# A change to a kernel

A Trainium2 kernel in Tile. Each change is traced through the code before it is run; then its result is given, and at the end why.

## The inputs

From the reference program:

~~~python
D_MODEL = 1024
BATCH = 1
SEQ = 256
DEPTH = 2
GRID_W = 64
CTX_LEN = 256
EPS = 1e-6
N_HEADS = 8
N_KV_HEADS = 2
HEAD_DIM = 64
GQA_GROUP = N_HEADS // N_KV_HEADS
WINDOW = 128
BLOCK = 128
ROPE_BASE = 10000.0
Q_DIM = N_HEADS * HEAD_DIM
KV_DIM = N_KV_HEADS * HEAD_DIM
FNET_GROUPS = 4
FNET_GROUP_DIM = 128
FNET_WIDTH = FNET_GROUPS * FNET_GROUP_DIM
CONV_DIM = 512
CONV_K = 3
N_BRANCH = 3
Q_OFF = 0
K_OFF = Q_OFF + Q_DIM
V_OFF = K_OFF + KV_DIM
F_OFF = V_OFF + KV_DIM
CX_OFF = F_OFF + FNET_WIDTH
CB_OFF = CX_OFF + CONV_DIM
CC_OFF = CB_OFF + CONV_DIM
GATE_OFF = CC_OFF + CONV_DIM
IN_DIM = GATE_OFF + N_BRANCH * D_MODEL
D_FF = 2816
N_EXPERTS = 8
TOP_K = 2
D_EXPERT = 3584
N_DENSE = (DEPTH + 1) // 2
N_MOE = DEPTH // 2
kernel_name = "hybrid_gated_parallel_dit_block"
_drawn_inputs = setup_inputs
def setup_inputs(seed: int = 0) -> dict:
    key = jax.random.key(seed)
    ks = jax.random.split(key, 32)
    D = D_MODEL
    nrm = lambda k, shape, s: jax.random.normal(k, shape, jnp.float32) * s
    gain = lambda k: 1.0 + nrm(k, (DEPTH, D), 0.05)
    return {
        "x": nrm(ks[0], (BATCH, SEQ, D), 1.0),
        "c": nrm(ks[1], (BATCH, D), 1.0),
        "ctx": nrm(ks[2], (BATCH, CTX_LEN, D), 1.0),
        "c_ctx": nrm(ks[3], (D,), 1.0),
        "w_mod": nrm(ks[4], (DEPTH, D, 6 * D), 0.5 * D ** -0.5),
        "b_mod": nrm(ks[5], (DEPTH, 6 * D), 0.02),
        "g_pre_mix": gain(ks[6]),
        "g_post_mix": gain(ks[7]),
        "g_pre_ffn": gain(ks[8]),
        "g_post_ffn": gain(ks[9]),
        "w_in": nrm(ks[10], (DEPTH, D, IN_DIM), D ** -0.5),
        "attn_sink": nrm(ks[11], (DEPTH, N_HEADS), 0.5),
        "w_conv": nrm(ks[12], (DEPTH, CONV_K, CONV_DIM), CONV_K ** -0.5),
        "w_attn_o": nrm(ks[13], (DEPTH, Q_DIM, D), Q_DIM ** -0.5),
        "w_fnet": nrm(ks[14], (DEPTH, FNET_WIDTH, D), FNET_WIDTH ** -0.5),
        "w_conv_out": nrm(ks[15], (DEPTH, CONV_DIM, D), CONV_DIM ** -0.5),
        "w_o": nrm(ks[16], (DEPTH, D, D), D ** -0.5),
        "w_ff_gate": nrm(ks[17], (N_DENSE, D, D_FF), D ** -0.5),
        "w_ff_up": nrm(ks[18], (N_DENSE, D, D_FF), D ** -0.5),
        "w_ff_down": nrm(ks[19], (N_DENSE, D_FF, D), D_FF ** -0.5),
        "w_router": nrm(ks[20], (N_MOE, D, N_EXPERTS), D ** -0.5),
        "b_router": nrm(ks[21], (N_MOE, N_EXPERTS), 0.01),
        "w_exp_gate": nrm(ks[22], (N_MOE, N_EXPERTS, D, D_EXPERT), D ** -0.5),
        "w_exp_up": nrm(ks[23], (N_MOE, N_EXPERTS, D, D_EXPERT), D ** -0.5),
        "w_exp_down": nrm(ks[24], (N_MOE, N_EXPERTS, D_EXPERT, D), D_EXPERT ** -0.5),
    }
def setup_inputs(seed=0):
    import zlib
    import numpy as np
    out = dict(_drawn_inputs(seed))
    spreads = {}
    factors = {'attn_sink': 26.134, 'b_router': 4.465}
    for name, (base, spread) in spreads.items():
        noise = np.random.default_rng([zlib.crc32(name.encode()), seed]).standard_normal(out[name].shape)
        drawn = base * np.exp(spread * noise) if base else spread * noise
        out[name] = __import__('jax').numpy.asarray(drawn.astype(out[name].dtype))
    for name, factor in factors.items():
        out[name] = (out[name] * factor).astype(out[name].dtype)
    return out
~~~

## The kernel

This version passes the check below. Parts that the changes do not touch are left out, as marked.

~~~python
from contextlib import ExitStack
from collections import deque
import concourse.bass as bass
import concourse.tile as tile
from concourse import mybir
from concourse._compat import with_exitstack
F32 = mybir.dt.float32
F32R = mybir.dt.float32r
BF16 = mybir.dt.bfloat16
I32 = mybir.dt.int32
AF = mybir.ActivationFunctionType
OP = mybir.AluOpType
AX = mybir.AxisListType
D = 1024
KD = 8
EPS = 1e-6
NE = 8
DFF = 2816
NFF = DFF // 128
DEX = 3584
NJ = DEX // 512
CAP = 128
Z_Q, Z_K, Z_V, Z_F, Z_CX, Z_CB, Z_CC, Z_G = 0, 4, 5, 6, 10, 14, 18, 22
FF_PARTS = (8, 8, 6)
SM = {}
_off = 0
for _n, _w in (("cc", 16), ("bmod", 96), ("g", 64), ("wconv", 24), ("sink", 16), ("brt", 8), ("wr", 64), ("erev", 8)):
    SM[_n] = (_off, _off + _w)
    _off += _w
SM_W = _off
AHEAD = 3
class Stream:
    def __init__(self, nc, raws, hl_pool, shape, ahead):
        self.nc = nc
        self.raws = raws
        self.hl_pool = hl_pool
        self.shape = shape
        self.ahead = ahead
        self.items = []
        self.raw = {}
        self.hl = deque()
        self.i_dma = 0
        self.i_do = 0
        self.spare = []
    def add(self, ap, fn=None):
        self.items.append((ap, fn))
    def loads(self):
        while self.i_dma < len(self.items) and len(self.raw) < len(self.raws):
            pool = self.raws[self.i_dma % len(self.raws)]
            t = pool.tile(self.shape, F32, name="raw", tag="raw")
            self.nc.sync.dma_start(out=t, in_=self.items[self.i_dma][0])
            self.raw[self.i_dma] = t
            self.i_dma += 1
    def split(self, t):
        pool = (self.spare.pop(0) if self.spare else None) or self.hl_pool
        h = pool.tile(self.shape, F32R, name="wh", tag="wh")
        l = pool.tile(self.shape, F32R, name="wl", tag="wl")
        self.nc.scalar.copy(h, t)
        self.nc.vector.tensor_sub(l, t, h)
        return h, l
    def one(self):
        fn = self.items[self.i_do][1]
        t = self.raw.pop(self.i_do)
        self.i_do += 1
        if fn is None:
            self.hl.append(self.split(t))
        else:
            fn(t)
        self.loads()
        return fn is None
    def pump(self, n=None):
        n = self.ahead if n is None else n
        self.loads()
        while len(self.hl) < n and self.i_do < len(self.items):
            self.one()
    def next(self):
        if not self.hl:
            self.pump(1)
        u = self.hl.popleft()
        self.pump()
        return u
def together(*gens):
    gens = list(gens)
    while gens:
        for g in list(gens):
            if next(g, None) is None:
                gens.remove(g)
def run(gen):
    for _ in gen:
        pass
@with_exitstack
def hybrid_kernel(ctx: ExitStack, tc: tile.TileContext, a: dict, out: bass.AP):
    nc = tc.nc
    PSUM = bass.MemoryType.PSUM
    def pool(name, bufs=1, side=None, space=None):
        kw = {"side": side} if side else {}
        if space is not None:
            kw["space"] = space
        return tc.tile_pool(name=name, bufs=bufs, **kw)
    cst = ctx.enter_context(pool("cst"))
    dense = ExitStack()
    hp = dense.enter_context(pool("hp"))
    mp = dense.enter_context(pool("mp"))
    ps_a = ctx.enter_context(pool("ps_a", 4, space=PSUM))
    ps_d = ctx.enter_context(pool("ps_d", 2, space=PSUM))
    ps_t = ctx.enter_context(pool("ps_t", 2, space=PSUM))
    ctx.enter_context(tc.manual_schedule())
    def bank(kind="a"):
        p = {"a": ps_a, "d": ps_d, "t": ps_t}[kind]
        return p.tile([128, 512], F32, name="bk" + kind, tag="bk" + kind)
    sm = cst.tile([128, SM_W], F32)
    nc.sync.dma_start(out=sm, in_=a["small"])
    ident = cst.tile([128, 128], F32)
    nc.sync.dma_start(out=ident, in_=a["ident"])
    x0s = ctx.enter_context(ExitStack())
    def smv(nm_, pat=None, **kw):
        v = sm[:, SM[nm_][0]:SM[nm_][1]]
        return v.rearrange(pat, **kw) if pat else v
    bmod = smv("bmod", "p (l v k) -> p l v k", l=2, v=6)
    gcol = smv("g", "p (n l k) -> p n l k", n=4, l=2)
    wconv = smv("wconv", "p (l c j) -> p l c j", l=2, c=4)
    sink = smv("sink", "p (l h) -> p l h", l=2)
    ones = cst.tile([128, 128], F32)
    nc.vector.memset(ones, 1.0)
    sil = cst.tile([128, KD, 2], F32)
    nc.scalar.activation(out=sil, in_=smv("cc", "p (k s) -> p k s", s=2), func=AF.Silu)
    silr = mp.tile([128, 2, D], F32, name="silr")
    for s, nm in enumerate(("c", "cctx")):
        src = a[nm]
        nc.gpsimd.dma_start(out=silr[:, s], in_=bass.AP(tensor=src.tensor, offset=src.offset, ap=[[0, 128], [1, D]]))
    nc.scalar.activation(out=silr, in_=silr, func=AF.Silu)
    junk = mp.tile([128, D], F32, name="junk")
    modc = [cst.tile([128, 6, 2, KD], F32, name=f"modc{l}") for l in range(2)]
    Scol = {}
    Hcol = {}
    GG = {}
    for l, w in ((0, 1), (0, 2), (1, 1), (1, 2)):
        Scol[l, w] = modc[l][:, 1 if w == 1 else 4]
        Hcol[l, w] = modc[l][:, 0 if w == 1 else 3]
    late = [None]
    def mod_finish(l, v, ns, ks, src=None):
        d = modc[l][:, v, :ns, ks]
        n = ks.stop - ks.start
        nc.vector.tensor_add(d, d if src is None else src, bmod[:, l, v, None, ks].to_broadcast([128, ns, n]))
        gi = {1: 0, 2: 1, 4: 2, 5: 3}.get(v)
        if gi is not None:
            g = gcol[:, gi, l, None, ks].to_broadcast([128, ns, n])
            if v in (1, 4):
                nc.vector.scalar_tensor_tensor(d, d, 1.0, g, op0=OP.add, op1=OP.mult)
            else:
                nc.vector.tensor_mul(d, d, g)
    def mod_unit(l, v, m, ns, form):
        def go(t):
            for s in range(ns):
                nc.vector.scalar_tensor_tensor(junk, t, 1.0, silr[:, s], op0=OP.mult, op1=OP.mult,
                                               accum_out=modc[l][:, v, s, m:m + 1])
            if m == 7:
                mod_finish(l, v, ns, slice(0, 8))
                if form != "col":
                    mod_rows(l, v, ns, form)
        return go
    def mod_rows(l, v, ns, name):
        GG[l, v] = (mp if l == 0 else late[0]).tile([128, ns, D], F32, name=name, tag=name)
        def diag(s, c):
            dg = mp.tile([128, 4, 128], F32, name="dg", tag="dg")
            for j in range(4):
                k = 4 * c + j
                nc.scalar.activation(out=dg[:, j], in_=ident, func=AF.Copy, scale=modc[l][:, v, s, k:k + 1])
            def mm():
                p = bank("t")
                nc.tensor.matmul(p, lhsT=ones, rhs=dg.rearrange("p j c -> p (j c)"), start=True, stop=True)
                evac(GG[l, v][:, s, c * 512:c * 512 + 512], p)
            defer(1, mm)
        for i, (s, c) in enumerate([(s, c) for s in range(ns) for c in range(2)]):
            defer(1 + 2 * i, lambda s=s, c=c: diag(s, c))
    pend = []
    def defer(n, fn):
        pend.append([n, fn])
    def tick():
        due = []
        for e in pend:
            e[0] -= 1
            if e[0] <= 0:
                due.append(e)
        for e in due:
            pend.remove(e)
            e[1]()
    def flush():
        while pend:
            tick()
    flip = [0]
    def evac(o, i):
        flip[0] ^= 1
        if flip[0]:
            nc.scalar.copy(o, i)
        else:
            nc.vector.tensor_copy(o, i)
    def split_act(hd, ld, src):
        nc.scalar.copy(hd, src)
        nc.vector.tensor_sub(ld, src, hd)
    def rinv_of(sp, ss):
        r = sp.tile([128, 1], F32, name="rinv", tag="rinv", bufs=4)
        nc.vector.tensor_scalar(r, ss, 1.0 / D, EPS, op0=OP.mult, op1=OP.add)
        nc.scalar.activation(out=r, in_=r, func=AF.Sqrt)
        nc.vector.reciprocal(r, r)
        return r
    def pre_norm(sp, xt, keep=None):
        xn = sp.tile([128, D], F32, name="xn", tag="xn", bufs=2)
        ss = sp.tile([128, 1], F32, name="ss", tag="ss", bufs=4)
        nc.scalar.activation(out=xn, in_=xt, func=AF.Square, accum_out=ss)
        yield 1
        r = rinv_of(sp, ss)
        yield 1
        nc.scalar.activation(out=xn, in_=xt, func=AF.Copy, scale=r[:, 0:1])
        if keep is not None:
            keep.append(xn)
        yield 1
    def to_fm(sp, xn, t, S, Hc, hH, hL):
        s = t // 2
        y = sp.tile([128, KD, 128], F32, name="yfm", tag="yfm")
        ps = []
        for c in range(2):
            p = bank("t")
            for j in range(4):
                k = c * 4 + j
                nc.tensor.transpose(p[:, j * 128:(j + 1) * 128], xn[:, k * 128:(k + 1) * 128], ident)
            ps.append(p)
        yield 1
        for j in range(4):
            for c in range(2):
                k = c * 4 + j
                pj = ps[c][:, j * 128:(j + 1) * 128]
                if c == 0:
                    nc.vector.tensor_scalar(y[:, k], pj, S[:, s, k:k + 1], Hc[:, s, k:k + 1], op0=OP.mult, op1=OP.add)
                else:
                    nc.scalar.activation(out=y[:, k], in_=pj, func=AF.Identity, scale=S[:, s, k:k + 1],
                                         bias=Hc[:, s, k:k + 1])
            if j == 1:
                yield 1
        yield 1
        tok = slice(t * 128, t * 128 + 128)
        nc.scalar.copy(hH[:, :, tok], y)
        yield 1
        nc.vector.tensor_sub(hL[:, :, tok], y, hH[:, :, tok])
        yield 1
    def post_norm(sp, p0, p1, xt, gg):
        jk = sp.tile([128, 512], F32, name="upd", tag="upd")
        ss = sp.tile([128, 2], F32, name="ss2", tag="ss2", bufs=4)
        nc.scalar.activation(out=jk, in_=p0, func=AF.Square, accum_out=ss[:, 0:1])
        nc.scalar.activation(out=jk, in_=p1, func=AF.Square, accum_out=ss[:, 1:2])
        yield 1
        s1 = sp.tile([128, 1], F32, name="ss", tag="ss", bufs=4)
        nc.vector.tensor_add(s1, ss[:, 0:1], ss[:, 1:2])
        r = rinv_of(sp, s1)
        yield 1
        for c, p in enumerate((p0, p1)):
            sl = slice(c * 512, c * 512 + 512)
            u = sp.tile([128, 512], F32, name="upd", tag="upd")
            nc.vector.scalar_tensor_tensor(u, p, r[:, 0:1], gg[:, sl], op0=OP.mult, op1=OP.mult)
            nc.vector.tensor_add(xt[:, sl], xt[:, sl], u)
            yield 1
    def both_norms(sp, p0, p1, xt, gg, keep):
        yield from post_norm(sp, p0, p1, xt, gg)
        yield from pre_norm(sp, xt, keep)
    dummy = cst.tile([128, 1], F32)
    nc.vector.memset(dummy, 1.0)
    def table(func):
        nc.scalar.activation(out=dummy, in_=dummy, func=func)
    def mm3(p, lh, ll, rh, rl, first, last):
        nc.tensor.matmul(p, lhsT=lh, rhs=rh, start=first, stop=False)
        nc.tensor.matmul(p, lhsT=lh, rhs=rl, start=False, stop=False)
        nc.tensor.matmul(p, lhsT=ll, rhs=rh, start=False, stop=last)
    def fm_tile(p, w, nk, XH, XL, tok, c0=0, width=128, mid=None):
        wh, wl = (u[:, :nk * width].rearrange("p (k c) -> p k c", c=width) for u in w)
        for k in range(nk):
            mm3(p, wh[:, k, c0:c0 + 128], wl[:, k, c0:c0 + 128], XH[:, k, tok], XL[:, k, tok], k == 0, k == nk - 1)
            if mid is not None and k % 2:
                mid()
    rawp = dense.enter_context(pool("rawp", 3))
    hlp = dense.enter_context(pool("hlp", 6))
    ws = Stream(nc, [rawp] * 3, hlp, [128, 1024], AHEAD)
    def z_order(l):
        o = [Z_K, Z_V] + [Z_Q + j for j in range(4)]
        for c in range(4):
            o += [Z_CX + c, Z_CC + c, Z_CB + c]
        return o + [Z_F + g for g in range(4)]
    def mods(l, todo):
        return [(a["wmodc"][l, v * 8 + m], mod_unit(l, v, m, ns, form)) for v, ns, form in todo for m in range(8)]
    def weave(units, extra):
        n, m = len(units), len(extra)
        d = 0
        for i, u in enumerate(units):
            while d < m and d * n <= i * m:
                ws.add(*extra[d])
                d += 1
            ws.add(u)
        for e in extra[d:]:
            ws.add(*e)
    def layer_units(l):
        u = [a["win"][l, i] for i in z_order(l)]
        for mpair in range(4):
            for m in (2 * mpair, 2 * mpair + 1):
                for b, w in enumerate(("wao", "wfn", "wco")):
                    u.append(a["win"][l, Z_G + b * 8 + m])
                    if m % 2 == 0:
                        u.append(a[w][l, mpair])
        return u
    weave(layer_units(0), mods(0, [(2, 2, "gg"), (3, 2, "col"), (4, 2, "col")]))
    for i in range(8):
        ws.add(a["wo"][0, i])
    ff_units = []
    m0 = 0
    for n in FF_PARTS:
        for m in range(m0, m0 + n):
            ff_units += [a["wfg"][m], a["wfu"][m]]
        for m in range(m0, m0 + n):
            ff_units.append(a["wfd"][m])
        m0 += n
    weave(ff_units, mods(0, [(5, 2, "gg")]) + mods(1, [(0, 2, "col"), (1, 2, "col")]))
    weave(layer_units(1), mods(1, [(2, 1, "gg1"), (3, 1, "gg3"), (4, 1, "gg4"), (5, 1, "gg2")]))
    for i in range(8):
        ws.add(a["wo"][1, i])
    xs = [None] * 4
    hH = hp.tile([128, KD, 512], F32R, name="hH", tag="hH")
    hL = hp.tile([128, KD, 512], F32R, name="hL", tag="hL")
    def load_x(xp0, xp1, q=None):
        x = [p.tile([128, D], F32, name=f"x{t}") for t, p in enumerate((xp0, xp0, xp1, xp1))]
        for t in range(4):
            src = a["x"] if t < 2 else a["ctx"]
            (q or nc.sync).dma_start(out=x[t], in_=src[(t % 2) * 128:(t % 2) * 128 + 128, :])
            yield x
    with ExitStack() as es:
        xp = es.enter_context(pool("x0", side="right"))
        sp = es.enter_context(pool("n0", side="right"))
        w0p = es.enter_context(pool("w0", 8, side="right"))
        units = [(k, v) for k in range(KD) for v in range(2)]
        w0 = []
        def load_w0(n):
            for _ in range(n):
                i = len(w0)
                if i == len(units):
                    return
                k, v = units[i]
                t = w0p.tile([128, 1024], F32, name="w0", tag="w0")
                nc.sync.dma_start(out=t, in_=a["wmodk"][k] if v == 0 else a["wmodc"][0, KD + k])
                w0.append(t)
        lx = load_x(xp, xp)
        for t in range(4):
            x = next(lx)
            load_w0(2)
        p_first = bank("d")
        xT = sp.tile([128, KD, 512], F32, name="xT")
        n_done = 0
        def column(k):
            t, u = w0[2 * k], w0[2 * k + 1]
            tv = t.rearrange("p (k c) -> p k c", c=128)
            for kk in range(KD):
                nc.tensor.matmul(p_first[:, 2 * k:2 * k + 2], lhsT=tv[:, kk], rhs=sil[:, kk, :],
                                 start=(kk == 0), stop=(kk == KD - 1))
            for s in range(2):
                nc.vector.scalar_tensor_tensor(junk, u, 1.0, silr[:, s], op0=OP.mult, op1=OP.mult,
                                               accum_out=modc[0][:, 1, s, k:k + 1])
            mod_finish(0, 0, 2, slice(k, k + 1), src=p_first[:, 2 * k:2 * k + 2, None])
            mod_finish(0, 1, 2, slice(k, k + 1))
        def affine(k):
            for s in range(2):
                xv = xT[:, k, s * 256:(s + 1) * 256]
                nc.vector.tensor_scalar(xv, xv, Scol[0, 1][:, s, k:k + 1], Hcol[0, 1][:, s, k:k + 1],
                                        op0=OP.mult, op1=OP.add)
            split_act(hH[:, k], hL[:, k], xT[:, k])
        for t in range(4):
            keep = []
            run(pre_norm(sp, x[t], keep))
            column(t)
            load_w0(2)
            for c in range(2):
                p = bank("t")
                for j in range(4):
                    k = c * 4 + j
                    nc.tensor.transpose(p[:, j * 128:(j + 1) * 128], keep[0][:, k * 128:(k + 1) * 128], ident)
                nc.scalar.copy(xT[:, 4 * c:4 * c + 4, t * 128:(t + 1) * 128], p.rearrange("p (k c) -> p k c", c=128))
        ws.loads()
        for k in range(KD):
            if k + 4 < KD:
                column(k + 4)
            affine(k)
            if k == 4:
                ws.pump(1)
        ws.pump()
    tail = []
    def run_tail(n=1):
        for _ in range(n):
            if tail:
                tail.pop(0)()
    xres = [None]
    xps = ExitStack()
    def mixing(l, ntok):
        nonlocal hH, hL
        last = l == 1
        nt = ntok // 128
        order = z_order(l)
        bes = ExitStack()
        bp = bes.enter_context(pool(f"br{l}"))
        at = bp.tile([128, 4, ntok], F32, name="at")
        co = bp.tile([128, 4, ntok], F32, name="co")
        ses = ExitStack()
        sp = ses.enter_context(pool(f"at{l}"))
        qH = sp.tile([128, 4, ntok], F32R, name="qH")
        qL = sp.tile([128, 4, ntok], F32R, name="qL")
        kH = sp.tile([128, 512], F32R, name="kH")
        kL = sp.tile([128, 512], F32R, name="kL")
        vT = sp.tile([128, 4, 128], F32, name="vT")
        nsk = sp.tile([128, 8], F32, name="nsk")
        nc.vector.tensor_scalar(nsk, sink[:, l], -1.0, None, op0=OP.mult)
        rot = sp.tile([128, 128], F32, name="rot")
        cs = sp.tile([128, 2, 256], F32, name="cs")
        maskb = sp.tile([128, 2, 128], F32, name="maskb")
        for nm, t in (("rot", rot), ("cs", cs), ("maskb", maskb)):
            nc.gpsimd.dma_start(out=t, in_=a[nm])
        def rope(dst):
            p = bank("t")
            nc.tensor.matmul(p[:, :256], lhsT=rot, rhs=dst, start=True, stop=True)
            t1 = sp.tile([128, 256], F32, name="rt", tag="rt")
            nc.vector.tensor_mul(t1, p[:, :256], cs[:, 1])
            nc.vector.tensor_mul(dst, dst, cs[:, 0])
            nc.vector.tensor_add(dst, dst, t1)
        cur = {}
        def conv(c, p):
            u = cur["cx"]
            nc.vector.tensor_mul(u, p, u)
            y = co[:, c]
            nc.vector.tensor_scalar(y, u, wconv[:, l, c, 1:2], None, op0=OP.mult)
            uv = u.rearrange("p (s n) -> p s n", n=256)
            yv = y.rearrange("p (s n) -> p s n", n=256)
            nc.vector.scalar_tensor_tensor(yv[:, :, 1:], uv[:, :, :255], wconv[:, l, c, 0:1], yv[:, :, 1:],
                                           op0=OP.mult, op1=OP.add)
            nc.vector.scalar_tensor_tensor(yv[:, :, :255], uv[:, :, 1:], wconv[:, l, c, 2:3], yv[:, :, :255],
                                           op0=OP.mult, op1=OP.add)
        def z_done(i, p):
            if i <= Z_V:
                n = ntok if i < Z_K else 512
                z = sp.tile([128, 512], F32, name="zt", tag="zt", bufs=3)
                nc.scalar.activation(out=z[:, :n], in_=p[:, :n], func=AF.Copy, scale=0.125 if i < Z_K else 1.0)
                def rest():
                    if i == Z_V:
                        p = bank("t")
                        for t in range(4):
                            nc.tensor.transpose(p[:, t * 128:(t + 1) * 128], z[:, t * 128:(t + 1) * 128], ident)
                        evac(vT, p.rearrange("p (t c) -> p t c", c=128))
                        return
                    rope(z[:, :256])
                    if i == Z_K:
                        split_act(kH, kL, z)
                    else:
                        split_act(qH[:, i], qL[:, i], z[:, :ntok])
                defer(2, rest)
            elif i < Z_CX:
                evac(fz[0][:, i - Z_F], p[:, :ntok])
            elif i < Z_CB:
                cx = sp.tile([128, ntok], F32, name="cx", tag="cx", bufs=2)
                nc.scalar.copy(cx, p[:, :ntok])
                cur["cx"] = cx
            elif i >= Z_CC:
                conv(i - Z_CC, p[:, :ntok])
            else:
                nc.vector.tensor_mul(co[:, i - Z_CB], co[:, i - Z_CB], p[:, :ntok])
        def z_tile(i, kind, mid=None):
            p = bank(kind)
            n = 512 if i in (Z_K, Z_V) else ntok
            fm_tile(p[:, :n], ws.next(), KD, hH, hL, slice(0, n), mid=mid)
            z_done(i, p)
            tick()
        fz = [None]
        if last:
            st = [(i, bank("a"), ws.next()) for i in order[:2]]
            for i, p, w in st:
                fm_tile(p[:, :256], w, KD, hH, hL, slice(0, 256))
            ws.ahead = AHEAD
            for n, i in enumerate(order[2:6]):
                z_tile(i, "d")
                if n == 0:
                    run_tail()
            run_tail()
            for i, p, w in st:
                fm_tile(p[:, 256:], w, KD, hH, hL, slice(256, 512))
                z_done(i, p)
        else:
            for i in order[:6]:
                z_tile(i, "a")
        def attention():
            batches = [(0, 0), (0, 1)] + ([] if last else [(1, 0), (1, 1)])
            P = {}
            def geom(b):
                s, qt = b
                k0, nk = (0, 4) if s == 0 else (2, 2)
                return s, qt, k0, nk, slice(s * 256 + qt * 128, s * 256 + qt * 128 + 128)
            def probs(b, kv):
                s, qt, k0, nk, tk = geom(b)
                rows = slice(kv * 64, kv * 64 + 64)
                keys = slice(k0 * 128, (k0 + nk) * 128)
                sk = sink[:, l, kv * 4:kv * 4 + 4]
                mx = sp.tile([128, 4], F32, name="mx", tag="mx", bufs=2)
                nm = sp.tile([128, 4], F32, name="nm", tag="nm", bufs=2)
                den = sp.tile([128, 4], F32, name="den", tag="den", bufs=2)
                es_ = sp.tile([128, 4], F32, name="es", tag="es", bufs=2)
                def scores(g):
# ... lines 507 to 516 left out
                    h = slice(2 * g, 2 * g + 2)
                    nc.vector.scalar_tensor_tensor(nm[:, h], mx[:, h], -1.0, nsk[:, kv * 4 + 2 * g:kv * 4 + 2 * g + 2],
                                                   op0=OP.mult, op1=OP.min)
                    return sl
                def exps(g, sl):
                    for j in (2 * g, 2 * g + 1):
                        nc.scalar.activation(out=P[b, kv][:, j, :nk * 128], in_=sl[j - 2 * g], func=AF.Exp,
                                             bias=nm[:, j:j + 1], accum_out=den[:, j:j + 1])
                s0 = scores(0)
                yield 1
                P[b, kv] = sp.tile([128, 4, 512], F32, name="P", tag="P", bufs=2)
                exps(0, s0)
                s1 = scores(1)
                nc.vector.tensor_add(es_, sk, nm)
                yield 1
                exps(1, s1)
                nc.scalar.activation(out=es_, in_=es_, func=AF.Exp)
                yield 1
                nc.vector.tensor_add(den, den, es_)
                nc.vector.reciprocal(den, den)
                p = P[b, kv]
                for j in range(4):
                    pj = p[:, j, :nk * 128]
                    if j % 2:
                        nc.vector.tensor_scalar(pj, pj, den[:, j:j + 1], None, op0=OP.mult)
                    else:
                        nc.scalar.activation(out=pj, in_=pj, func=AF.Copy, scale=den[:, j:j + 1])
                yield 1
            def pv(b):
                s, qt, k0, nk, tk = geom(b)
                o = bank("a")
                PT = {}
                def tr(kt):
                    for kv in range(2):
                        p = bank("t")
                        for j in range(4):
                            nc.tensor.transpose(p[:, j * 128:(j + 1) * 128], P[b, kv][:, j, kt * 128:(kt + 1) * 128],
                                                ident)
                        t = sp.tile([128, 512], F32, name="PT", tag="PT", bufs=4)
                        evac(t, p)
                        PT[kt, kv] = t
                def mm(kt):
                    for kv in range(2):
                        r = slice(kv * 64, kv * 64 + 64)
                        nc.tensor.matmul(o[r, :], lhsT=vT[:, k0 + kt, r], rhs=PT[kt, kv],
                                         start=(kt == 0), stop=(kt == nk - 1))
# ... lines 563 to 572 left out
            yield from probs(batches[0], 0)
            for n, b in enumerate(batches):
                yield from probs(b, 1)
                nx = None
# ... lines 577 to 589 left out
        def mid():
            state[0] += 1
            while state[1] * 4 * (len(fill) - 1) <= state[0] * n_steps:
                next(att, None)
                state[1] += 1
# ... lines 595 to 602 left out
        sH = brp.tile([128, 3, 4, ntok], F32R, name="sH")
        sL = brp.tile([128, 3, 4, ntok], F32R, name="sL")
        atH, fnH, coH = (sH[:, i] for i in range(3))
        atL, fnL, coL = (sL[:, i] for i in range(3))
        with pool(f"ff{l}") as sp:
            fz[0] = sp.tile([128, 4, ntok], F32, name="fz")
            cdsd = sp.tile([128, 256], F32, name="cdsd")
            cnsn = sp.tile([128, 2, 2, 256], F32, name="cnsn")
            for nm, t in (("cdsd", cdsd), ("cnsn", cnsn)):
                nc.gpsimd.dma_start(out=t, in_=a[nm])
            for n, i in enumerate(order[18:]):
                z_tile(i, "d")
                for h in ((atH, atL, at), (coH, coL, co)):
                    split_act(h[0][:, n], h[1][:, n], h[2][:, n])
            A = {}
            def st1(g):
                A[g] = sp.tile([128, nt, 256], F32, name="fA", tag="fA", bufs=2)
                for t2 in range(nt // 2):
                    p = bank("t")
                    for t in range(2):
                        tt = 2 * t2 + t
                        nc.tensor.matmul(p[:, t * 256:(t + 1) * 256], lhsT=fz[0][:, g, tt * 128:(tt + 1) * 128],
                                         rhs=cdsd, start=True, stop=True)
                    evac(A[g][:, 2 * t2:2 * t2 + 2], p.rearrange("p (t c) -> p t c", c=256))
            def st2(g):
                p = bank("d")
                for s in range(ntok // 256):
                    o = p[:, s * 256:(s + 1) * 256]
                    for n2 in range(2):
                        for part in range(2):
                            nc.tensor.matmul(o, lhsT=A[g][:, 2 * s + n2, part * 128:(part + 1) * 128],
                                             rhs=cnsn[:, part, n2], start=(n2 == 0 and part == 0),
                                             stop=(n2 == 1 and part == 1))
                split_act(fnH[:, g], fnL[:, g], p[:, :ntok])
# ... lines 637 to 644 left out
        mgH = mgp.tile([128, KD, ntok], F32R, name="mgH")
        mgL = mgp.tile([128, KD, ntok], F32R, name="mgL")
        allt = slice(0, ntok)
        ws.ahead = 2
        with pool(f"gs{l}") as sp:
            for mpair in range(4):
                wb = []
                for mm in range(2):
                    m = 2 * mpair + mm
                    acc = sp.tile([128, ntok], F32, name="acc", tag="acc")
                    for b, (bH, bL) in enumerate(((atH, atL), (fnH, fnL), (coH, coL))):
                        pg = bank("a")[:, :ntok]
                        fm_tile(pg, ws.next(), KD, hH, hL, allt)
                        sg = sp.tile([128, ntok], F32, name="sg", tag="sg", bufs=2)
                        nc.scalar.activation(out=sg, in_=pg, func=AF.Sigmoid)
                        if mm == 0:
                            wb.append(ws.next())
# ... lines 662 to 677 left out
        xr = xres[0]
        gg = GG[l, 2]
        wes = ExitStack()
        sp = wes.enter_context(pool(f"wn{l}", side="right"))
        xes = ExitStack()
        ws.spare = [None] * (6 - len(ws.hl)) + [xes.enter_context(pool(f"wx{l}", 2, side="right"))] * 2
        if l == 0:
            hH = hp.tile([128, KD, 512], F32R, name="hH", tag="hH")
            hL = hp.tile([128, KD, 512], F32R, name="hL", tag="hL")
        def wo_mm(p, w, u, t):
            wh, wl = (v.rearrange("p (k c) -> p k c", c=512) for v in w)
            tok = slice(t * 128, t * 128 + 128)
            for k2 in range(2):
                k = u * 2 + k2
                nc.tensor.matmul(p, lhsT=mgH[:, k, tok], rhs=wh[:, k2], start=(k == 0), stop=False)
                nc.tensor.matmul(p, lhsT=mgL[:, k, tok], rhs=wh[:, k2], start=False, stop=False)
                nc.tensor.matmul(p, lhsT=mgH[:, k, tok], rhs=wl[:, k2], start=False, stop=(k == 7))
# ... lines 695 to 697 left out
        def fin(t):
            return both_norms(sp, pc[t][0], pc[t][1], xr[t], gg[:, t // 2], xns)
        def fm(t):
            return to_fm(sp, xns[t], t, Scol[0, 2], Hcol[0, 2], hH, hL)
# ... lines 702 to 716 left out
        if l == 0:
            tail.append(lambda: together(fin(3), fm(2)))
            def rest():
                run(fm(3))
                wes.close()
# ... lines 722 to 724 left out
        else:
            run(post_norm(sp, pc[1][0], pc[1][1], xr[1], gg[:, 0]))
            xes.close()
            wes.close()
            mes.close()
    def dense_ffn():
        nonlocal hH, hL
        xr = xres[0]
        gg = GG[0, 5] if (0, 5) in GG else None
        with pool("ffn") as fp:
            f = fp.tile([128, 4, D], F32, name="f")
# ... lines 736 to 738 left out
            for part, n in enumerate(FF_PARTS):
                hdH = fp.tile([128, 8, 512], F32R, name="hdH", tag="hdH")
                hdL = fp.tile([128, 8, 512], F32R, name="hdL", tag="hdL")
                def hidden(i, pg, pu):
                    sg = fp.tile([128, 512], F32, name="fsg", tag="fsg", bufs=2)
                    nc.scalar.activation(out=sg, in_=pg, func=AF.Silu)
                    nc.vector.tensor_mul(sg, sg, pu)
                    split_act(hdH[:, i], hdL[:, i], sg)
                i = 0
                if part == 0:
# ... lines 749 to 758 left out
                    table(AF.Silu)
                    for u, (p, w) in enumerate(st):
                        fm_tile(p[:, 256:], w, KD, hH, hL, slice(256, 512))
                        if u % 2:
# ... lines 763 to 768 left out
                    fm_tile(pg, ws.next(), KD, hH, hL, slice(0, 512))
                    fm_tile(pu, ws.next(), KD, hH, hL, slice(0, 512))
                    hidden(i, pg, pu)
                    tick()
                    i += 1
                def down(p, w, i, t, c):
                    tok = slice(t * 128, t * 128 + 128)
                    sl = slice(c * 512, c * 512 + 512)
                    wh, wl = w
                    nc.tensor.matmul(p, lhsT=hdH[:, i, tok], rhs=wh[:, sl], start=(i == 0), stop=False)
                    nc.tensor.matmul(p, lhsT=hdL[:, i, tok], rhs=wh[:, sl], start=False, stop=False)
                    nc.tensor.matmul(p, lhsT=hdH[:, i, tok], rhs=wl[:, sl], start=False, stop=(i == n - 1))
                if part < 2:
                    pf = [[bank("a"), None] for _ in range(4)]
                    for t, kd in enumerate("ddtt"):
                        pf[t][1] = bank(kd)
                    for i in range(n):
                        w = ws.next()
                        for t in range(4):
                            for c in range(2):
                                down(pf[t][c], w, i, t, c)
                    for t in range(4):
                        for c in range(2):
                            d = f[:, t, c * 512:c * 512 + 512]
                            if part == 0:
                                evac(d, pf[t][c])
                            else:
                                nc.vector.tensor_add(d, pf[t][c], d)
                    m0 += n
            flush()
            hH = hp.tile([128, KD, 512], F32R, name="hH", tag="hH")
            hL = hp.tile([128, KD, 512], F32R, name="hL", tag="hL")
            gg = GG[0, 5]
            nes = ExitStack()
            sp = nes.enter_context(pool("fnrm", side="right"))
            wd = []
            xns = []
            table(AF.Sqrt)
            def fin(t):
                return both_norms(sp, f[:, t, :512], f[:, t, 512:], xr[t], gg[:, t // 2], xns)
            def fm(t):
                return to_fm(sp, xns[t], t, Scol[1, 1], Hcol[1, 1], hH, hL)
            ws.ahead = 0
            for t in range(4):
                pt = [bank("d" if t == 2 else "a") for _ in range(2)]
                for i in range(n):
                    if t == 0:
                        wd.append(ws.next())
                    for c in range(2):
                        down(pt[c], wd[i], i, t, c)
                    if t >= 2 and i == 1:
                        together(fin(t - 1), fm(t - 2))
                if t == 3:
                    ws.ahead = 2
                    ws.pump()
                for c in range(2):
                    d = f[:, t, c * 512:c * 512 + 512]
                    nc.vector.tensor_add(d, pt[c], d)
                if t == 0:
                    run(fin(0))
            run(fin(3))
            hes.close()
            tail.append(lambda: run(fm(2)))
            def rest():
                run(fm(3))
                nes.close()
                xps.close()
                late[0] = ctx.enter_context(pool("late", side="right"))
            tail.append(rest)
    mixing(0, 512)
    dense_ffn()
    mixing(1, 256)
    xr = xres[0]
    dense.close()
    mo = ctx.enter_context(pool("mo"))
    rp = ctx.enter_context(pool("mraw", 5))
    mh = ctx.enter_context(pool("mhl", 3))
    iota = cst.tile([128, CAP], F32)
    nc.gpsimd.iota(iota, pattern=[[1, CAP]], base=0, channel_multiplier=0, allow_small_or_imprecise_dtypes=True)
    onesb = cst.tile([128, 128], BF16)
    nc.vector.memset(onesb, 1.0)
    trib = cst.tile([128, 128], BF16)
    nc.vector.memset(trib, 1.0)
    nc.gpsimd.affine_select(out=trib, in_=trib, pattern=[[1, 128]], compare_op=OP.is_gt, fill=0.0, base=0,
                            channel_multiplier=-1)
    h2H = mo.tile([128, 2, D], F32R, name="h2H")
    h2L = mo.tile([128, 2, D], F32R, name="h2L")
    f = mo.tile([128, 2, D], F32, name="fm")
    lg = mo.tile([128, 2, NE], F32, name="lg")
    gate = mo.tile([128, 2, NE], F32, name="gate")
    mask = mo.tile([128, 2, NE], F32, name="mask")
    maskh = mo.tile([128, 2, NE], BF16, name="maskh")
    rank = mo.tile([128, 2, NE], F32, name="rank")
    nc.vector.memset(f, 0.0)
    wr = smv("wr", "p (k e) -> p k e", e=NE)
    with pool("rt") as sp:
        for t in range(2):
            keep = []
            run(pre_norm(sp, xr[t], keep))
            xn = keep[0]
            nc.vector.tensor_mul(xn, xn, GG[1, 4][:, 0])
            nc.vector.tensor_add(xn, xn, GG[1, 3][:, 0])
            split_act(h2H[:, t], h2L[:, t], xn)
            hf = sp.tile([128, KD, 128], F32, name="hf", tag="hf")
            for c in range(2):
                p = bank("t")
                for j in range(4):
                    k = c * 4 + j
                    nc.tensor.transpose(p[:, j * 128:(j + 1) * 128], xn[:, k * 128:(k + 1) * 128], ident)
                evac(hf[:, 4 * c:4 * c + 4], p.rearrange("p (k c) -> p k c", c=128))
            p = bank("d")
            for k in range(KD):
                nc.tensor.matmul(p[:, :NE], lhsT=hf[:, k], rhs=wr[:, k], start=(k == 0), stop=(k == KD - 1))
            nc.vector.tensor_add(lg[:, t], p[:, :NE], smv("brt"))
        def small(n, w=NE, dt=F32):
            return sp.tile([128, 2, w], dt, name=n)
        erev = smv("erev")[:, None, :].to_broadcast([128, 2, NE])
        oh = []
        mv = []
        for r in range(2):
            m = small(f"m{r}", 1)
            nc.vector.reduce_max(out=m, in_=lg, axis=AX.X)
            e = small(f"e{r}")
            nc.vector.tensor_tensor(e, lg, m.to_broadcast([128, 2, NE]), op=OP.is_equal)
            nc.vector.tensor_mul(e, e, erev)
            b = small(f"b{r}", 1)
            nc.vector.reduce_max(out=b, in_=e, axis=AX.X)
            nc.vector.tensor_tensor(e, e, b.to_broadcast([128, 2, NE]), op=OP.is_equal)
            mv.append(m)
            oh.append(e)
            if r == 0:
                nc.vector.scalar_tensor_tensor(lg, e, -3.0e38, lg, op0=OP.mult, op1=OP.add)
        dl = small("dl", 1)
        nc.vector.tensor_sub(dl, mv[1], mv[0])
        nc.scalar.activation(out=dl, in_=dl, func=AF.Exp)
        w1 = small("w1", 1)
        nc.vector.tensor_scalar(w1, dl, 1.0, None, op0=OP.add)
        nc.vector.reciprocal(w1, w1)
        nc.vector.tensor_mul(dl, dl, w1)
# ... lines 908 to 919 left out
        nc.vector.scalar_tensor_tensor(rank, p[:, :2 * NE].rearrange("p (t e) -> p t e", e=NE), 1.0, mask,
                                       op0=OP.add, op1=OP.mult)
        nc.vector.tensor_scalar(rank, rank, -1.0, None, op0=OP.add)
        cnt = mo.tile([128, NE + 1], I32, name="cnt")
        mxc = mo.tile([128, 1], F32, name="mxc")
# ... lines 925 to 927 left out
    def prep(e, base):
        P = mo.tile([128, 2, CAP], F32R, name="P1", tag="P1", bufs=2)
        rk = rank
        if base:
            rk = mo.tile([128, 2, NE], F32, name="rk2", tag="rk2")
            nc.vector.tensor_scalar(rk, rank, float(-base), None, op0=OP.add)
        for t in range(2):
            nc.vector.tensor_scalar(P[:, t], iota, rk[:, t, e:e + 1], None, op0=OP.is_equal)
        xH = mo.tile([128, KD, CAP], F32R, name="xeH", tag="xeH", bufs=2)
        xL = mo.tile([128, KD, CAP], F32R, name="xeL", tag="xeL", bufs=2)
# ... lines 938 to 946 left out
        PT = mo.tile([128, 256], F32R, name="PT1", tag="PT1", bufs=2)
# ... lines 948 to 954 left out
        gs = mo.tile([128, 1], F32, name="gs", tag="gs", bufs=2)
        nc.scalar.copy(gs, p[:, 256:257])
        return xH, xL, PT, gs
    def experts(stream, which, base):
        seq = [(e, j) for e in which for j in range(NJ)]
        for i, ej in enumerate(seq):
            for h in range(2):
                stream.add(a["weg"][ej[0], ej[1], h])
# ... lines 963 to 972 left out
        def combine(e, py, pr_):
            xH, xL, PT, gs = pr_
            yH = mo.tile([128, D], F32R, name="yH", tag="yH")
            yL = mo.tile([128, D], F32R, name="yL", tag="yL")
            for c in range(2):
                sl = slice(c * 512, c * 512 + 512)
                nc.scalar.activation(out=yH[:, sl], in_=py[c], func=AF.Copy, scale=gs[:, 0:1])
                nc.vector.scalar_tensor_tensor(yL[:, sl], py[c], gs[:, 0:1], yH[:, sl], op0=OP.mult, op1=OP.subtract)
            def late():
                for t in range(2):
                    for c in range(2):
                        sl = slice(c * 512, c * 512 + 512)
                        p = bank("t")
                        nc.tensor.matmul(p, lhsT=PT[:, t * 128:(t + 1) * 128], rhs=yH[:, sl], start=True, stop=False)
                        nc.tensor.matmul(p, lhsT=PT[:, t * 128:(t + 1) * 128], rhs=yL[:, sl], start=False, stop=True)
                        nc.vector.tensor_add(f[:, t, sl], p, f[:, t, sl])
            defer(2, late)
        def gemm_up(p, xH, xL):
            for h in range(2):
                wh, wl = (v.rearrange("p (k c) -> p k c", c=512) for v in stream.next())
                for k4 in range(4):
                    k = 4 * h + k4
                    nc.tensor.matmul(p, lhsT=xH[:, k], rhs=wh[:, k4], start=(k == 0), stop=False)
                    nc.tensor.matmul(p, lhsT=xL[:, k], rhs=wh[:, k4], start=False, stop=False)
                    nc.tensor.matmul(p, lhsT=xH[:, k], rhs=wl[:, k4], start=False, stop=(k == KD - 1))
        prev = None
        def transposes(pv):
            hid = pv["hid"]
            p = bank("t")
            for kk in range(4):
                nc.tensor.transpose(p[:, kk * 128:(kk + 1) * 128], hid[:, kk * 128:(kk + 1) * 128], ident)
            hH_ = mo.tile([128, 4, 128], F32R, name="htH", tag="htH", bufs=2)
            hL_ = mo.tile([128, 4, 128], F32R, name="htL", tag="htL", bufs=2)
            split_act(hH_, hL_, p.rearrange("p (k c) -> p k c", c=128))
            pv["hT"] = (hH_, hL_)
# ... lines 1008 to 1026 left out
        for n, e in enumerate(which):
            for j in range(NJ):
# ... lines 1029 to 1034 left out
                sg = mo.tile([128, 512], F32, name="esg", tag="esg", bufs=2)
                nc.scalar.activation(out=sg, in_=pg, func=AF.Silu)
                hid = mo.tile([128, 512], F32, name="ehid", tag="ehid", bufs=2)
                nc.vector.tensor_mul(hid, sg, pu)
# ... lines 1039 to 1059 left out
def _layout(inputs):
# ... lines 1061 to 1064 left out
    def cols(w, width, kn):
        K, N = w.shape[-2:]
        lead = w.shape[:-2]
        w = w.reshape(*lead, kn, 128, N // width, width)
        n = len(lead)
        w = w.transpose(*range(n), n + 2, n + 1, n, n + 3)
        return c(w.reshape(*lead, N // width, 128, kn * width))
# ... lines 1072 to 1096 left out
    def put(n, v):
        sm[:, SM[n][0]:SM[n][1]] = v.reshape(128, -1)
# ... lines 1099 to 1102 left out
    put("g", g.reshape(4, 2, 8, 128).transpose(3, 0, 1, 2))
    put("wconv", f["w_conv"].reshape(2, 3, 4, 128).transpose(3, 0, 2, 1))
    put("sink", np.broadcast_to(f["attn_sink"].reshape(1, 16), (128, 16)))
    put("brt", np.broadcast_to(f["b_router"].reshape(1, 8), (128, 8)))
# ... lines 1107 to 1133 left out
def kernel(**inputs):
# ... lines 1135 to 1141 left out
    for name, v in arrays.items():
        feed["in_" + name] = v
        args[name] = nc.dram_tensor("in_" + name, v.shape, mybir.dt.from_np(v.dtype), kind="ExternalInput").ap()
    out = nc.dram_tensor("out_0", (256, 1024), F32, kind="ExternalOutput").ap()
# ... lines 1146 to 1150 left out
~~~

## The check

Each version is built for the chip and then run in the instruction-level simulator with its race detector on. The run must end, and the outputs must be finite and agree with the reference within bounds. A version can fail by a data race, a semaphore race, a deadlock, NaN or inf, wrong values, a read of memory that it has not written, or a refusal by the build. The simulator fills memory that was never written with NaN and refuses most reads of bytes that still belong to an earlier tile. Tile gives a tile its slot at its first write; tiles of one tag take their slots in the order in which the code first writes them, while other ready work may be reordered; a deadlock over slots is found when the kernel is built.

## Change 1, to the kernel above

~~~diff
--- before.py
+++ after.py
@@ -305,7 +305,9 @@
                     if m % 2 == 0:
                         u.append(a[w][l, mpair])
         return u
-    weave(layer_units(0), mods(0, [(2, 2, "gg"), (3, 2, "col"), (4, 2, "col")]))
+    u0 = layer_units(0)
+    weave(u0[:22], [])
+    weave(u0[22:], mods(0, [(2, 2, "gg"), (3, 2, "col"), (4, 2, "col")]))
     for i in range(8):
         ws.add(a["wo"][0, i])
     ff_units = []
@@ -316,8 +318,10 @@
         for m in range(m0, m0 + n):
             ff_units.append(a["wfd"][m])
         m0 += n
-    weave(ff_units, mods(0, [(5, 2, "gg")]) + mods(1, [(0, 2, "col"), (1, 2, "col")]))
-    weave(layer_units(1), mods(1, [(2, 1, "gg1"), (3, 1, "gg3"), (4, 1, "gg4"), (5, 1, "gg2")]))
+    weave(ff_units[:50], mods(0, [(5, 2, "gg")]) + mods(1, [(0, 2, "col"), (1, 2, "col")])
+          + mods(1, [(v, 1, "col") for v in (2, 3, 4, 5)]))
+    weave(ff_units[50:], [])
+    weave(layer_units(1), [])
     for i in range(8):
         ws.add(a["wo"][1, i])
     xs = [None] * 4
@@ -429,7 +433,7 @@
             u = cur["cx"]
             nc.vector.tensor_mul(u, p, u)
             y = co[:, c]
-            nc.vector.tensor_scalar(y, u, wconv[:, l, c, 1:2], None, op0=OP.mult)
+            nc.scalar.activation(out=y, in_=u, func=AF.Copy, scale=wconv[:, l, c, 1:2])
             uv = u.rearrange("p (s n) -> p s n", n=256)
             yv = y.rearrange("p (s n) -> p s n", n=256)
             nc.vector.scalar_tensor_tensor(yv[:, :, 1:], uv[:, :, :255], wconv[:, l, c, 0:1], yv[:, :, 1:],
@@ -834,6 +838,8 @@
                 nes.close()
                 xps.close()
                 late[0] = ctx.enter_context(pool("late", side="right"))
+                for v, nm in ((2, "gg1"), (3, "gg3"), (4, "gg4"), (5, "gg2")):
+                    mod_rows(1, v, 1, nm)
             tail.append(rest)
     mixing(0, 512)
     dense_ffn()
~~~

### Trace

1. The diff, in order.
- Layer-0 queue: the 22 z units carry no modulation items. The 24 items for (0,2), (0,3) and (0,4) are woven into the remaining 36 units.
- Dense queue: the first 50 of 66 units carry 56 items, which are (0,5), (1,0), (1,1) and (1,2..5), the last four as "col". The last 16 units and all of layer 1 carry none.
- `conv`: the centre tap moves from VectorE to ScalarE. It reads `u` and writes `co[:, c]`.
- The tail `rest` of `dense_ffn`: four calls `mod_rows(1, v, 1, nm)` after `late[0]` is set. They touch tiles gg1..gg4 in "late", tag "dg" in `mp`, and PSUM tag "bkt".

2. Layer-0 order. `z_order` has 6+12+4 = 22 entries, so the split at 22 is exact. The rule becomes `d*36 <= i*24`. At i=0, d=0 is added; item 7 (v=2, m=7) enters at i=11. At i=35 item 23 (v=4, m=7), the last, is added, and `for e in extra[d:]` appends nothing. It still precedes wo[0,0]. `one()` consumes in order, so `Scol[0,2]` is finished before the wo units are split. The split count and `6 - len(ws.hl)` do not change. Closed.

3. Are the rows of GG[0,2] written before `post_norm` reads them? `mod_rows` stores the tile at once and defers diagonals to counts 1, 3, 5 and 7. They now start in the gate phase. Whether that phase calls `tick` or `flush` is in omitted lines of `mixing`. The old layer-1 queue put gg3 at i=28 and gg2 at i=57, also in that phase, and both had to be emitted before `dense.close()`. Nothing printed makes this a fault; it stays unproven.

4. Dense queue. `d*50 <= i*56` places item 7 before unit 7, where the old rule had it at i=20. GG[0,5] and GG[0,2] share tag "gg" with one buffer in `mp`. Can GG[0,5] be written before `fin(3)` has read GG[0,2]? The prologue holds its `st` units plus those ahead in six `hlp` slots, so at most u0..u5 are split before the tails. Item 7 stands after u6. The second-half `fm_tile(p[:, 256:], ...)` needs `fm(3)`, hence `fin(3)`, first. `mod_rows` then defers its writes further. Closed.

5. At i=49, d reaches 54; item 55 trails, before unit 50. All of `modc[1]` is finished before the layer-1 tail. The form "col" still runs `mod_finish` with v = 2, 3, 4, 5 and ns=1, so bias and gain are applied once. `junk` and `silr` are live. Closed.

6. `conv`. ScalarE may take a [128,1] scale from SBUF; `u` and `y` are SBUF F32. `u` is produced by `tensor_mul(u, p, u)` and both edge taps follow on `y`. Tile orders these across engines. Copy with a column scale gives the same product. Closed.

7. New tail calls, space and names. `late[0]` is set on the line before. The four tiles are [128,1,1024] F32, 4 KiB each, under the same names and in the same pool as before. The later readers are GG[1,2], GG[1,3], GG[1,4] and GG[1,5]. No growth.

8. Pending list, by hand. With ns=1 each call appends diagonals at counts 1 and 3. After four calls `pend` holds A(1), A'(3), B(1), B'(3), C(1), C'(3), D(1), D'(3). The tail runs after the z tiles `order[2:6]`. Then the `st` loop runs Z_K and Z_V, each adding `defer(2, rest)`, with no `tick`.

9. First tick after that: A, B, C and D are all due together. Each does `dg = mp.tile([128, 4, 128], F32, name="dg", tag="dg")`, and `mp` has bufs=1. Each writes dg with four ScalarE activations, and the reader is deferred by `defer(1, mm)`. Code order on ScalarE is therefore write dgA, write dgB, dgC, dgD, with mmA emitted only at the next tick. dgB's first write needs dgA released, which needs mmA on TensorE. The old spacing `1 + 2 * i` put one diagonal between two matmuls, and items eight apart kept the calls separate; one buffer was enough for that.

10. Is this only a stall, or a cycle? mmA alone needs dgA, which is written, and a "bkt" bank. Next tick, in `pend` order: Z_K rest, Z_V rest, then mmA, mmB, mmC, mmD. "bkt" has two slots. The K rotation takes one, the V transposes the other, and mmA needs one back. The K bank is released by VectorE's `tensor_mul(t1, p[:, :256], cs[:, 1])`. If a `z_tile` lies between the ticks, its `ws.next()` emits `scalar.copy(h, t)` and `vector.tensor_sub(l, t, h)` before that. The copy stands behind dgB on ScalarE, the subtraction waits for it, the multiply waits behind the subtraction, and mmA waits for the bank. That closes a loop.

11. What if the two ticks are adjacent, as omitted lines could make them? Then the K multiply can run, mmA gets its bank and dgB is written. mmB then needs a bank. The V bank is freed by `evac(vT, ...)`: on ScalarE it stands behind dgC and dgD, on VectorE behind kL's subtraction, which waits for the kH copy behind dgD. mmA's own evacuation is behind the same work. dgC waits for mmB. The loop closes again.

12. What would open it? Moving the independent ScalarE copies ahead of the blocked dg writes. No data cycle exists: dgB needs mmA, and mmA does not need dgB. The Trainium skill says ScalarE and VectorE queues are strict FIFO, so emitted order binds on the chip. The kernel enters `tc.manual_schedule()`, which points to code order per engine, though its exact freedom is not shown. The cycle is thus strong under code order and absent if ready work is lifted past it.

13. Weighing. Queue order, `conv`, tag "gg" and row values hold on the printed lines; ticks in the gate phase are unproven. The one serious fault is four diagonals due in one tick on the single "dg" slot, with their matmuls behind work that needs ScalarE. It would be met while slots are assigned in the build. The expected result is a deadlock over slots, with a real chance of passing if the scheduler reorders around the blocked writes.

Verdict before the run: it deadlocks (chance of passing: 35 in 100).

### Result

The version deadlocked.

~~~text
DeadlockException: Deadlock detected!
Tile raw_6854 (needed by I-6855, InstDMACopy from kernel.py::51) is waiting for a slot of tag 'raw' (without tag= or offset=, a tile's tag is its name) of pool 'rawp' (bufs=3); all of that tag's slots are held by raw_6571, raw_6612, raw_6735.
Tile dg_6781 (needed by I-6782, InstActivation from kernel.py::168) is waiting for a slot of tag 'dg' (without tag= or offset=, a tile's tag is its name) of pool 'mp' (bufs=1); all of that tag's slots are held by dg_6776.
Tile bkt_6808 (needed by I-6809, InstMatmult from kernel.py::171) is waiting for a slot of tag 'bkt' (without tag= or offset=, a tile's tag is its name) of pool 'ps_t' (bufs=2); all of that tag's slots are held by bkt_6799, bkt_6805.
If the tiles on a line above must be live at the same time, raise bufs= for their tag or give some of them another tag.
  line 1152, in kernel: with tile.TileContext(nc) as tc:
~~~

## Trying a fix

Step 9 found this fault. dg_6781 waits for the one `dg` slot, held by dg_6776, five numbers earlier: one tile and its four activations, with no matmul between. bkt_6808 and raw_6854 wait too. A repair must put each `mm` before the next diagonal.

~~~diff
--- before.py
+++ after.py
@@ -160,5 +160,5 @@
                     mod_rows(l, v, ns, form)
         return go
-    def mod_rows(l, v, ns, name):
+    def mod_rows(l, v, ns, name, at=0):
         GG[l, v] = (mp if l == 0 else late[0]).tile([128, ns, D], F32, name=name, tag=name)
         def diag(s, c):
@@ -173,5 +173,5 @@
             defer(1, mm)
         for i, (s, c) in enumerate([(s, c) for s in range(ns) for c in range(2)]):
-            defer(1 + 2 * i, lambda s=s, c=c: diag(s, c))
+            defer(at + 1 + 2 * i, lambda s=s, c=c: diag(s, c))
     pend = []
     def defer(n, fn):
@@ -839,6 +839,6 @@
                 xps.close()
                 late[0] = ctx.enter_context(pool("late", side="right"))
-                for v, nm in ((2, "gg1"), (3, "gg3"), (4, "gg4"), (5, "gg2")):
-                    mod_rows(1, v, 1, nm)
+                for n_, (v, nm) in enumerate(((2, "gg1"), (3, "gg3"), (4, "gg4"), (5, "gg2"))):
+                    mod_rows(1, v, 1, nm, 4 * n_)
             tail.append(rest)
     mixing(0, 512)
~~~

The eight diagonals fall due at ticks 1, 3, up to 15, and their matmuls at 2, 4, up to 16, so one `dg` slot suffices without more space. The new risk is that later matmuls may take `bkt` banks between attention steps, or that the last rows come late for their readers. The earlier version already wrote rows during both phases, and layer 1 offers sixteen z ticks after the tail, so passing is likely. A second fault in the moved queue items could still show. Chance of passing: 80 in 100.

The patched version passed the check.

The run confirms that spacing the diagonals lets the version pass; it was not run on a chip. The patch cures the fault and keeps every part of the change, but the last row's matmul comes at tick 16, not 4. "A repair must put each `mm` before the next diagonal" is too strong: enough `dg` slots would be another place to mend, if space allows. "sixteen z ticks" counts twelve in left-out lines, so it is a guess.

## Why change 1 failed

A tile whose reader is queued for the next tick stays live across that tick. With one slot, the write of a second such tile in the same tick waits on ScalarE for the first tile's `mm`. That is only a stall unless an `mm` in the chain needs something queued behind the wait. Here `dg_6781` is the third diagonal and waits for the `mm` of the second, `dg_6776`. That `mm` needs `bkt_6808`, and both banks are held by the V transposes and the first `mm`, whose evacuations stand behind the blocked writes. Before the change the row units stood eight modulation items apart in the weight queue, and `1 + 2 * i` left a tick between the diagonals of one call.

On a chip. The build stops while the instructions are being ordered, so no program exists and nothing reaches a chip.

The trace in hindsight. The verdict before the run was right. Step 9 decided it, and step 11 gives the branch that the ids fit: counting one id per tile and per instruction from dg_6781 leaves no room for a `z_tile` before K's `rest`, and the first `mm` has its bank while the second lacks one. Step 10's branch, ending "mmA waits for the bank", was conditional and is not this run's.

Step 8 is false where "`pend` holds A(1), A'(3), ...": the last query unit's `defer(2, rest)` has had one tick, so its `rest` with count 1 stands ahead of A. The cycle is unchanged.

The result settles step 12's doubt: the builder did not lift the later copies past the blocked writes. Step 3's doubt about the gate phase is settled for the check, since the patched version keeps that queue. Steps 3, 4 and 11 rested partly on left-out lines.

To carry over. When deferred helper calls that were spaced by a queue are issued together, list which fall due in the same tick and compare the live tiles with `bufs` of each tag. Include the evacuations queued behind the blocked writes on the same engine.
